# A change to a kernel

A Trainium2 kernel in raw Bass for eight cores. Each change is traced through the code before it is run; then its result is given, and at the end why.

## The inputs

From the reference program:

~~~python
D_MODEL = 1024
BATCH = 8
SEQ = 2048
DEPTH = 4
GRID_W = 64
HEAD_DIM = 64
N_Q_HEADS = 8
N_KV_HEADS = 2
Q_GROUP = N_Q_HEADS // N_KV_HEADS
ATTN_DIM = N_Q_HEADS * HEAD_DIM
KV_DIM = N_KV_HEADS * HEAD_DIM
Q_BLOCK = 128
ROPE_THETA = 10000.0
ROPE_AXIS_DIM = HEAD_DIM // 2
CONV_HEADS = 8
CONV_DIM = CONV_HEADS * HEAD_DIM
IN_DIM = ATTN_DIM + 2 * KV_DIM + 3 * CONV_DIM
MIX_DIM = ATTN_DIM + CONV_DIM
POOL_WINDOWS = (2, 4, 8, 16)
POOL_GROUP = D_MODEL // len(POOL_WINDOWS)
D_FF = 2816
N_EVEN = (DEPTH + 1) // 2
N_ODD = DEPTH // 2
RMS_EPS = 1e-6
kernel_name = "hybrid_attn_shortconv_pool_convffn_encoder"
def setup_inputs(seed: int = 0) -> dict:
    key = jax.random.key(seed)
    ks = jax.random.split(key, 12)
    f32 = jnp.float32
    x = jax.random.normal(ks[0], (BATCH, SEQ, D_MODEL), f32)
    norm_g = 1.0 + 0.05 * jax.random.normal(ks[1], (DEPTH, 4, D_MODEL), f32)
    mix_w_in = jax.random.normal(ks[2], (N_EVEN, D_MODEL, IN_DIM), f32) * D_MODEL ** -0.5
    q_norm_g = 1.0 + 0.05 * jax.random.normal(ks[3], (N_EVEN, HEAD_DIM), f32)
    k_norm_g = 1.0 + 0.05 * jax.random.normal(ks[4], (N_EVEN, HEAD_DIM), f32)
    sconv_w = jax.random.normal(ks[5], (N_EVEN, 3, CONV_DIM), f32) * 3 ** -0.5
    mix_w_out = jax.random.normal(ks[6], (N_EVEN, MIX_DIM, D_MODEL), f32) * MIX_DIM ** -0.5
    pool_w = jax.random.normal(ks[7], (N_ODD, len(POOL_WINDOWS), POOL_GROUP, POOL_GROUP), f32) * POOL_GROUP ** -0.5
    pool_scale = 1.0 + 0.1 * jax.random.normal(ks[8], (N_ODD, D_MODEL), f32)
    ffn_w_up = jax.random.normal(ks[9], (DEPTH, D_MODEL, 2 * D_FF), f32) * D_MODEL ** -0.5
    ffn_conv_w = jax.random.normal(ks[10], (DEPTH, 3, 2 * D_FF), f32) * 3 ** -0.5
    ffn_w_down = jax.random.normal(ks[11], (DEPTH, D_FF, D_MODEL), f32) * D_FF ** -0.5
    return {"x": x, "norm_g": norm_g, "mix_w_in": mix_w_in, "q_norm_g": q_norm_g,
            "k_norm_g": k_norm_g, "sconv_w": sconv_w, "mix_w_out": mix_w_out,
            "pool_w": pool_w, "pool_scale": pool_scale, "ffn_w_up": ffn_w_up,
            "ffn_conv_w": ffn_conv_w, "ffn_w_down": ffn_w_down}
~~~

## The kernel

This version passes the check below. Parts that the changes do not touch are left out, as marked.

~~~python
import itertools
from contextlib import ExitStack
import numpy as np
import concourse.bass as bass
import concourse.mybir as mybir
from concourse.bass_utils import run_bass_kernel_spmd
F32 = mybir.dt.float32
BF16 = mybir.dt.bfloat16
AF = mybir.ActivationFunctionType
ALU = mybir.AluOpType
S = 2048
D = 1024
NCH = 8
DFF = 2816
NFC = 22
DEPTH = 4
# ... lines 17 to 19 left out
SB_END = 229344
GR = 32
PERM64 = np.array([(d + 16) if (d % 32) < 16 else (d - 16) for d in range(64)])
POOL_W = (2, 4, 8, 16)
# ... lines 24 to 27 left out
        self.off = {}
    def add(self, name, ncols):
        self.off[name] = self.n
# ... lines 31 to 47 left out
    for gi in range(4):
# ... lines 49 to 52 left out
PL = make_prm_layout()
def fm(vec, nchunk):
    return np.ascontiguousarray(vec.reshape(nchunk, 128).T)
def pack_prm(norm_g, q_norm_g, k_norm_g, sconv_w, pool_scale, ffn_conv_w):
    prm = np.zeros((128, PL.n), np.float32)
# ... lines 58 to 77 left out
    for o_ in range(2):
        o = PL.off[f"psc{o_}"]
        prm[:, o:o + 8] = fm(pool_scale[o_], 8)
    for gi in range(4):
# ... lines 82 to 113 left out
    for base in (768 + 512, 768 + 1024, 768):
# ... lines 115 to 122 left out
def pack_w_out(w):
    return np.ascontiguousarray(w.reshape(8, 128, 8, 128).transpose(2, 1, 0, 3).reshape(8, 128, 1024))
def pack_w_up(w):
    u = w[:, :DFF].reshape(8, 128, NFC, 128)
    g = w[:, DFF:].reshape(8, 128, NFC, 128)
# ... lines 128 to 134 stand in the diff
    __slots__ = ("ap", "space", "lo", "hi", "p0", "p1")
    def __init__(self, ap, space, lo, hi, p0, p1):
        self.ap, self.space, self.lo, self.hi, self.p0, self.p1 = ap, space, lo, hi, p0, p1
class Buf:
    def __init__(self, t, space, off, ncols, es):
        self.t, self.space, self.off, self.ncols, self.es = t, space, off, ncols, es
    def __call__(self, c0, c1, p0=0, p1=128):
# ... lines 142 to 179 left out
class Prog:
# ... lines 181 to 183 left out
        self.sb_top = SB_BASE
# ... lines 185 to 188 left out
        self.at = {"sb": [[set() for _ in range(nsb)] for _ in range(2)],
                   "ps": [[set() for _ in range(nps)] for _ in range(2)]}
# ... lines 191 to 194 left out
        self.bias = 0
    def alloc(self, ncols, dtype, name=None):
        es = 4 if dtype == F32 else 2
        nbytes = (ncols * es + 31) // 32 * 32
        off = self.sb_top
        self.sb_top += nbytes
        assert self.sb_top <= SB_END, f"SBUF overflow {self.sb_top}"
        self.nbuf += 1
        t = self.nc.alloc_sbuf_tensor_at(f"{name or 'b'}_{self.nbuf}", [128, ncols], dtype, offset=off)
        return Buf(t, "sb", off, ncols, es)
    def alloc_at(self, off, ncols, dtype, name=None):
        es = 4 if dtype == F32 else 2
        self.nbuf += 1
        t = self.nc.alloc_sbuf_tensor_at(f"{name or 'b'}_{self.nbuf}", [128, ncols], dtype, offset=off)
        return Buf(t, "sb", off, ncols, es)
# ... lines 210 to 223 left out
    def add(self, eng, fn, reads=(), writes=(), dma=None, cost=100.0, table=None):
# ... lines 225 to 232 left out
        op.eng = eng
# ... lines 234 to 365 left out
    def emit(self):
        nc = self.nc
        with ExitStack() as st:
# ... lines 369 to 377 left out
            for eng in by_eng:
                seen = {}
                for op in by_eng[eng]:
                    last = {}
                    for p in op.deps:
                        po = self.ops[p]
                        key = ("d", po.dsem) if po.is_dma else ("e", po.eng)
                        at = po.dval if po.is_dma else place[p]
# ... lines 386 to 400 left out
            def run(engname, e):
                for op, last in plan[engname]:
                    need = []
                    for key, (_, p) in last:
                        sem = dsem[key[1]] if key[0] == "d" else esem[key[1]]
                        need.append((sem, self.ops[p].sigval))
# ... lines 407 to 419 left out
            with nc.Block() as block:
                @block.tensor
                def _(e):
                    run("pe", e)
                @block.scalar
                def _(e):
                    run("act", e)
                @block.vector
                def _(e):
                    run("dve", e)
                @block.gpsimd
                def _(e):
                    run("pool", e)
                @block.sync
                def _(e):
# ... lines 435 to 439 left out
    return n
def act_ns(out, ptrs):
    return 110.0 + 90.0 * ptrs + 0.833 * width(out)
def dve_ns(out, psum):
# ... lines 444 to 449 stand in the diff
    def __call__(self, c0, c1, p0=0, p1=128):
        assert 0 <= c0 < c1 <= self.ncols
        return self.parent(self.base + c0, self.base + c1, p0, p1)
class DummyBuf:
    def __call__(self, c0, c1, p0=0, p1=128):
        return View(None, "sb", 0, 0, p0, p1)
class Builder:
    def __init__(self, layers, plan=None):
        self.layers = layers
# ... lines 459 to 462 left out
        P = Prog(nc)
        P.record = plan is None
        self.P = P
        dt = nc.dram_tensor
        self.d_x = dt("xT", [NCH, 128, S], F32, kind="ExternalInput").ap()
        self.d_prm = dt("prm", [128, PL.n], F32, kind="ExternalInput").ap()
        self.d_cos = dt("cosT", [128, S], F32, kind="ExternalInput").ap()
        self.d_sin = dt("sinT", [128, S], F32, kind="ExternalInput").ap()
        self.d_win = dt("w_in", [2, NIN, 128, 1024], F32, kind="ExternalInput").ap()
# ... lines 472 to 478 stand in the diff
        self.xT = P.alloc(NCH * S, F32, "xT")
        self.HW = S + 2
        self.hT = P.alloc(NCH * self.HW, BF16, "hT")
        self.prm = P.alloc(PL.n, F32, "prm")
# ... lines 483 to 506 stand in the diff
    def xt(self, c, t0, t1):
        return self.xT(c * S + t0, c * S + t1)
    def ht(self, c, t0, t1):
        return self.hT(c * self.HW + t0 + 1, c * self.HW + t1 + 1)
# ... lines 511 to 513 left out
    def mm(self, out, lhsT, rhs, start, stop, cost=None):
        self.P.add("pe", lambda e: e.matmul(out.ap, lhsT.ap, rhs.ap, start=start, stop=stop),
                   reads=[lhsT, rhs], writes=[out],
                   cost=max(60.0, 2.5 + width(out) / 2.4) if cost is None else cost)
    def act(self, out, in_, func, bias=None, scale=1.0):
        reads = [in_]
        kw = {}
        if bias is not None:
            reads.append(bias)
            kw["bias"] = bias.ap
        if isinstance(scale, View):
            reads.append(scale)
            kw["scale"] = scale.ap
        else:
            kw["scale"] = float(scale)
        op = self.P.add("act", lambda e: e.activation(out=out.ap, in_=in_.ap, func=func, **kw),
                   reads=reads, writes=[out], cost=act_ns(out, len(reads) - 1), table=TABLE.get(func))
        op.rank = op.idx + self.P.bias + self.act_bias
# ... lines 532 to 535 left out
    def tt(self, eng, out, in0, in1, op):
        self.P.add(eng, lambda e: e.tensor_tensor(out=out.ap, in0=in0.ap, in1=in1.ap, op=op),
                   reads=[in0, in1], writes=[out], cost=self.ew_ns(eng, out, (in0, in1)))
    def stt(self, eng, out, in0, scalar, in1, op0, op1):
        reads = [in0, in1]
        if isinstance(scalar, View):
            reads.append(scalar)
            sc = scalar.ap
        else:
            sc = float(scalar)
        self.P.add(eng, lambda e: e.scalar_tensor_tensor(out=out.ap, in0=in0.ap, scalar=sc, in1=in1.ap, op0=op0, op1=op1),
                   reads=reads, writes=[out], cost=self.ew_ns(eng, out, (in0, in1)) + 40.0)
    def ts(self, eng, out, in0, s1, op0, s2=None, op1=None):
        reads = [in0]
        a1 = s1
        if isinstance(s1, View):
            reads.append(s1)
            a1 = s1.ap
        a2 = s2
        if isinstance(s2, View):
            reads.append(s2)
            a2 = s2.ap
        if op1 is None:
            self.P.add(eng, lambda e: e.tensor_scalar(out=out.ap, in0=in0.ap, scalar1=a1, scalar2=None, op0=op0),
                       reads=reads, writes=[out], cost=self.ew_ns(eng, out, (in0,)))
        else:
            self.P.add(eng, lambda e: e.tensor_scalar(out=out.ap, in0=in0.ap, scalar1=a1, scalar2=a2, op0=op0, op1=op1),
                       reads=reads, writes=[out], cost=self.ew_ns(eng, out, (in0,)))
    def recip(self, out, in_):
        self.P.add("dve", lambda e: e.reciprocal(out=out.ap, in_=in_.ap), reads=[in_], writes=[out], cost=100.0 + 6.37 * width(out))
    def memset(self, eng, out, val):
        self.P.add(eng, lambda e: e.memset(out.ap, val), writes=[out])
    def copy(self, eng, out, in_):
        self.P.add(eng, lambda e: e.tensor_copy(out=out.ap, in_=in_.ap), reads=[in_], writes=[out],
                   cost=self.ew_ns(eng, out, (in_,)))
# ... lines 571 to 573 left out
                   cost=dve_ns(out, False) + 60.0)
    def dma_in(self, queue, out, src_ap, key):
        self.P.add(queue, lambda e: e.dma_start(out=out.ap, in_=src_ap), writes=[out], dma=key,
# ... lines 577 to 592 stand in the diff
    def w_get(self, src_fn, ncols):
        if self.plan is None:
            self.w_reqs.append((src_fn, ncols))
            return self.dummy
        i = self.w_next_get
        self.w_next_get += 1
        assert self.plan[i][1] == ncols
# ... lines 600 to 610 stand in the diff
        while self.w_next_issue < len(self.plan) and self.w_next_issue < self.w_next_get + self.W_AHEAD:
            j = self.w_next_issue
            src_fn, ncols = self.plan[j]
            size = ncols * 2
            lo = self.w_head
            if lo + size > self.WRING_BYTES:
                lo = 0
            hi = lo + size
# ... lines 619 to 623 left out
            buf = self.w_bufcache[key]
            semk = f"w{j % self.W_NSEM}"
            op = self.P.add("pool", (lambda sf, b, n: (lambda e: e.dma_start(out=b(0, n).ap, in_=sf())))(src_fn, buf, ncols),
                            writes=[buf(0, ncols)], dma=semk, cost=ncols * 128 * 2 / 130.0)
            prev = self.w_semlast.get(semk)
# ... lines 629 to 631 left out
            self.w_items[j] = (lo, hi, buf, op)
            self.w_head = hi
            self.w_next_issue += 1
# ... lines 635 to 642 stand in the diff
        self.memset("dve", self.ones(0, 128), 1.0)
        self.memset("dve", self.blk(0, 128), 0.0)
# ... lines 645 to 873 stand in the diff
        def nb():
            turn[0] += 1
            return turn[1][turn[0] % len(turn[1])]
# ... lines 877 to 880 left out
        def win_get(k):
            return self.w_get((lambda e_=e, k_=k: self.d_win[e_, k_]), 1024)
        def proj(bank, wsl, t0, n=512):
# ... lines 884 to 888 left out
        self.P.add("dve", lambda en: en.reduce_max(out=self.cst(2, 3).ap, in_=self.prm(oq, oq + 64).ap,
                                                   axis=mybir.AxisListType.X, apply_absolute_value=True),
                   reads=[self.prm(oq, oq + 64)], writes=[self.cst(2, 3)])
        self.P.add("dve", lambda en: en.reduce_max(out=self.cst(3, 4).ap, in_=self.prm(ok, ok + 64).ap,
                                                   axis=mybir.AxisListType.X, apply_absolute_value=True),
# ... lines 894 to 901 stand in the diff
            self.dma_in("sp", ct(0, 512), self.d_cos[:, t0:t0 + 512], "cos0")
            self.dma_in("sp", stb(0, 512), self.d_sin[:, t0:t0 + 512], "sin0")
        def rope(wsl, tt, gname, j):
# ... lines 905 to 918 stand in the diff
            self.tt("pool", t1(0, 512), t1(0, 512), t2(0, 512), ALU.add)
            if j is not None:
                self.tt("dve", qT(j * S + t0, j * S + t0 + 512), t1(0, 512), r(0, 512), ALU.mult)
# ... lines 922 to 926 left out
        def values(wv, tk):
            b = nb()
            for kc in range(NCH):
                self.mm(self.bank(b, 0, 128), self.ht(kc, tk * 128, tk * 128 + 128),
                        wv(kc * 128, kc * 128 + 128), kc == 0, kc == NCH - 1)
# ... lines 932 to 943 stand in the diff
            wgb = win_get(13 + c)
            for tt in range(4):
# ... lines 946 to 952 stand in the diff
            for tt in range(4):
# ... lines 954 to 965 stand in the diff
            for d in range(NCH):
                wsl = self.w_get((lambda e_=e, d_=d: self.d_wout[e_, d_]), 1024)
                b = ybanks[d % len(ybanks)]
# ... lines 969 to 976 stand in the diff
                    self.copy("dve", evv, self.bank(b))
                    self.tt("pool", sq(0, 512), evv, evv, ALU.mult)
                else:
                    self.act(sq(0, 512), self.bank(b), AF.Square)
                    self.act(evv, self.bank(b), AF.Copy, scale=gv)
                if pend is not None:
                    self.mm(self.bank(sbank), self.ones(0, 128), pend(0, 512), d == 1, False)
                    yield
# ... lines 985 to 991 stand in the diff
                if shadow:
                    self.stt("dve", evv, evv, self.pc(f"g{li}_1", d), r(0, 512), ALU.mult, ALU.mult)
                    self.tt("dve", xv, xv, evv, ALU.add)
                else:
# ... lines 996 to 1002 stand in the diff
                else:
# ... lines 1004 to 1029 stand in the diff
            yield from queries(2)
            have[0] = 2
            yield from conv(2)
# ... lines 1033 to 1035 left out
        def outs():
            while landed[0] < 1:
                yield
            yield from outproj(0, (6,), 7, True, evs[0])
        landed = [0]
        fill = itertools.chain(rest(), outs())
# ... lines 1042 to 1053 stand in the diff
            g = j // 2
            sb0 = (i % 2) * 2
            for hh in range(2):
                p0, p1 = hh * 64, hh * 64 + 64
# ... lines 1058 to 1060 left out
            pt = ptbig[i % 3]
# ... lines 1062 to 1064 left out
        def pv_step(i):
            j, qt, kc = steps[i]
            g = j // 2
            pt = ptbig[i % 3]
# ... lines 1069 to 1079 left out
        for i in range(len(steps) + 1):
            if i < len(steps):
                j, qt, kc = steps[i]
# ... lines 1083 to 1092 left out
            if i >= 1:
                P.bias = -4000
                pv_step(i - 1)
# ... lines 1096 to 1104 stand in the diff
def get_builder(layers):
    key = tuple(layers)
    if key not in _CACHE:
# ... lines 1108 to 1144 left out
~~~

## The check

Each version is built for the chip and then run in the instruction-level simulator with its race detector on. The run must end, and the outputs must be finite and agree with the reference within bounds. A version can fail by a data race, a semaphore race, a deadlock, NaN or inf, wrong values, a read of memory that it has not written, or a refusal by the build. The simulator fills memory that was never written with NaN and refuses most reads of bytes that still belong to an earlier tile. The race detector takes semaphore waits and drains, with what follows from them, as order. Queue order serves between TensorE's matmuls and transposes, except in the row-tile case below; on another engine it does not order a compute instruction's write after an earlier compute instruction's read, whatever the distance. It also counts as data races, when nothing orders them, two engines on one PSUM bank and 32-partition quadrant, reads included; two matmuls from different row tiles of one tiling mode into one bank and quadrant; and two Pool instructions in which different Q7 cores both read or both write the same 16 partitions, the cores being counted from each operand's start partition. A wait on an engine's compute instruction covers its earlier compute instructions. Most reads of SBUF or PSUM bytes last written under another tensor's name are refused, padding included.

## Change 1, to the kernel above

~~~diff
--- before.py
+++ after.py
@@ -128,7 +128,7 @@
     ug = np.stack([u, g], axis=3)
     return np.ascontiguousarray(ug.transpose(2, 1, 0, 3, 4).reshape(NFC, 128, 2048))
 def pack_w_dn(w):
-    return np.ascontiguousarray(w.reshape(NFC, 128, 1024))
+    return np.ascontiguousarray(w.reshape(2, 11, 128, 8, 128).transpose(3, 0, 2, 1, 4).reshape(16, 128, 1408))
 def pack_w_pool(w):
     return np.ascontiguousarray(w.reshape(4, 2, 128, 256).transpose(0, 2, 1, 3).reshape(4, 128, 512))
 class View:
@@ -444,6 +444,7 @@
     return (200.0 if psum else 160.0) + 1.042 * width(out)
 def pool_ns(out):
     return 120.0 + 2.33 * width(out)
+WMAX = 688
 class Sub:
     def __init__(self, parent, base, ncols):
         self.parent, self.base, self.ncols = parent, base, ncols
@@ -472,7 +473,7 @@
         self.d_wout = dt("w_out", [2, 8, 128, 1024], F32, kind="ExternalInput").ap()
         self.d_wpool = dt("w_pool", [2, 4, 128, 512], F32, kind="ExternalInput").ap()
         self.d_wup = dt("w_up", [DEPTH, NFC, 128, 2048], F32, kind="ExternalInput").ap()
-        self.d_wdn = dt("w_dn", [DEPTH, NFC, 128, 1024], F32, kind="ExternalInput").ap()
+        self.d_wdn = dt("w_dn", [DEPTH, 16, 128, 1408], F32, kind="ExternalInput").ap()
         self.d_y = dt("yT", [NCH, 128, S], F32, kind="ExternalOutput").ap()
         pst = nc.alloc_psum_tensor("ps", [128, 4096], F32)
         self.ps = Buf(pst, "ps", 0, 4096, 4)
@@ -483,24 +484,57 @@
         self.ones = P.alloc(128, BF16, "ones")
         self.blk = P.alloc(128, BF16, "blk")
         self.cst = P.alloc(8, F32, "cst")
-        self.sqbig = P.alloc(8 * 512, BF16, "sqb")
-        self.sqb = [Sub(self.sqbig, k * 512, 512) for k in range(8)]
-        self.sqi = 0
-        self.tmp = [P.alloc(512, F32, "tmp") for _ in range(8)]
+        self.pgt = P.alloc(8, F32, "pgt")
+        self.psw = P.alloc(8, F32, "psw")
+        self.hsave = P.alloc(64, F32, "hsave")
         self.w_init()
-        self.tmi = 0
-        self.phase_base = P.sb_top
+        o = P.sb_top
+        self.sq_off = o
+        o += 8192
+        self.tmp_off = o
+        o += 4 * 4 * WMAX + 2 * 4 * WMAX
+        self.act_off = o
+        o += 30720
+        self.ev_off = o
+        o += 8 * 4 * WMAX
+        self.mix_off = o
+        assert o + 8192 <= SB_END, o
+        self.sqr = [P.alloc_at(self.sq_off + k * 2 * WMAX, WMAX, BF16, "sq") for k in range(4)]
+        self.ugr = [P.alloc_at(self.tmp_off + k * 4 * WMAX, WMAX, F32, "ug") for k in range(4)]
+        self.nrr = [P.alloc_at(self.tmp_off + (4 + k) * 4 * WMAX, WMAX, F32, "nr") for k in range(2)]
+        self.evs = [P.alloc_at(self.ev_off + k * 4 * WMAX, WMAX, F32, "ev") for k in range(8)]
+        self.actb = P.alloc_at(self.act_off, NFC * WMAX, BF16, "act")
+        WB = WMAX + 16
+        off = self.mix_off
+        self.rb = P.alloc_at(off, 32 + WMAX, F32, "rb")
+        off += 2880
+        self.hb = [P.alloc_at(off + q * 8 * WB, WB, F32, "hb") for q in range(2)]
+        self.sm = [P.alloc_at(off + q * 8 * WB + 4 * WB, WB, F32, "sm") for q in range(2)]
+        assert off + 16 * WB <= SB_END
+        self.turn = {}
         self.uid = 0
         self.act_bias = 0
+        self.store_out = False
+        self.out_ops = []
+        self.side = None
+        self.light = False
+        self.ev_free = NCH
         self.build()
+    def nxt(self, name, of):
+        k = self.turn.get(name, -1) + 1
+        self.turn[name] = k
+        return of[k % len(of)]
+    def unit(self, u, h, off=0):
+        ap = self.ps.t[0:128, u * 1024:(u + 1) * 1024].rearrange("p (a c) -> p a c", a=2)[:, :, off:off + h]
+        return View(ap, "ps", u * 4096, u * 4096 + 4096, 0, 128)
+    def two(self, v):
+        return View(v.ap.rearrange("p (a c) -> p a c", a=2), v.space, v.lo, v.hi, v.p0, v.p1)
+    def pair(self, u, n, buf):
+        if n <= 512:
+            return self.bank(2 * u, 0, n), buf(0, n)
+        return self.unit(u, n // 2), self.two(buf(0, n))
     def bank(self, b, c0=0, c1=512, p0=0, p1=128):
         return self.ps(b * 512 + c0, b * 512 + c1, p0, p1)
-    def nsq(self):
-        self.sqi = (self.sqi + 1) % len(self.sqb)
-        return self.sqb[self.sqi]
-    def ntmp(self):
-        self.tmi = (self.tmi + 1) % len(self.tmp)
-        return self.tmp[self.tmi]
     def pc(self, name, c=0):
         o = PL.off[name] + c
         return self.prm(o, o + 1)
@@ -577,16 +611,15 @@
                    cost=width(out) * 128 * 4 / 180.0)
     def dma_out(self, queue, dst_ap, in_, key):
         return self.P.add(queue, lambda e: e.dma_start(out=dst_ap, in_=in_.ap), reads=[in_], dma=key, cost=width(in_) * 128 * 4 / 180.0)
-    WRING_BYTES = 18432
-    W_AHEAD = 6
-    W_NSEM = 8
+    WRING_BYTES = 17920
+    W_AHEAD = 10
+    W_NSEM = 12
     def w_init(self):
         self.wbase = self.P.alloc(self.WRING_BYTES // 2, BF16, "wring")
         self.w_reqs = []
         self.w_next_get = 0
         self.w_next_issue = 0
         self.w_head = 0
-        self.w_dead = 0
         self.w_items = {}
         self.w_bufcache = {}
         self.w_semlast = {}
@@ -600,11 +633,10 @@
         self.w_fill()
         assert i in self.w_items, "weight ring too small for live set"
         return self.w_items[i][2]
-    def w_release(self):
+    def w_release(self, buf):
         if self.plan is None:
             return
-        self.w_dead = self.w_next_get
-        for k in [k for k in self.w_items if k < self.w_dead]:
+        for k in [k for k in self.w_items if k < self.w_next_get and self.w_items[k][2] is buf]:
             del self.w_items[k]
         self.w_fill()
     def w_fill(self):
@@ -635,8 +667,6 @@
     def build(self):
         P = self.P
         self.dma_in("sp", self.prm(0, PL.n), self.d_prm, "prm")
-        self.store_out = False
-        self.out_ops = []
         for tt in range(4):
             for c in range(NCH):
                 self.dma_in("sp", self.xt(c, tt * 512, tt * 512 + 512), self.d_x[c][:, tt * 512:tt * 512 + 512], f"x{tt}_{c}")
@@ -645,229 +675,254 @@
         self.memset("dve", self.blk(0, 64, 0, 64), 1.0)
         self.memset("dve", self.blk(64, 128, 64, 128), 1.0)
         self.memset("dve", self.cst(0, 1), EPS)
+        for c in range(NCH):
+            self.memset("pool", self.hT(c * self.HW, c * self.HW + 1), 0.0)
+            self.memset("pool", self.hT(c * self.HW + S + 1, c * self.HW + S + 2), 0.0)
         for li in self.layers:
-            P.sb_top = self.phase_base
             if li % 2 == 0:
                 self.attn_mixer(li)
-            else:
-                self.pool_mixer(li)
-            P.sb_top = self.phase_base
+                self.pool_setup(li + 1)
             self.ffn(li)
+        self.drain()
         fin = P.add("sp", None)
         fin.deps = [o.idx for o in self.out_ops]
         if self.plan is not None:
             P.emit()
-    def x_rstd(self, t0, n, statbank, out=None):
+    def pull(self, k):
+        while k > 0 and self.side is not None:
+            k -= 1
+            if next(self.side, 0) == 0:
+                self.side = None
+    def drain(self):
+        while self.side is not None:
+            self.pull(64)
+    def stat_mm(self, u, sq, n, first, last):
+        if n <= 512:
+            self.mm(self.bank(2 * u, 0, n), self.ones(0, 128), sq(0, n), first, last)
+            return
+        h = n // 2
+        for a in range(2):
+            self.mm(self.bank(2 * u + a, 0, h), self.ones(0, 128), sq(a * h, a * h + h), first, last)
+    def rstd(self, u, n, out):
+        pv, t = self.pair(u, n, self.nxt("nr", self.nrr))
+        self.act(t, pv, AF.Ln, bias=self.cst(0, 1), scale=1.0 / D)
+        self.act(out, View(t.ap if n <= 512 else t.ap.rearrange("p a c -> p (a c)"), t.space, t.lo, t.hi, 0, 128), AF.Exp, scale=-0.5)
+    def x_stat(self, u, x0, n):
         for c in range(NCH):
-            sq = self.nsq()
-            xv = self.xt(c, t0, t0 + n)
-            self.act(sq(0, n), xv, AF.Square)
-            self.mm(self.bank(statbank, 0, n), self.ones(0, 128), sq(0, n), c == 0, c == NCH - 1)
-        return self.rsqrt_bank(statbank, n, 1.0 / D, out=out)
-    def rsqrt_bank(self, statbank, n, scale, out=None):
-        ln = self.ntmp()
-        self.act(ln(0, n), self.bank(statbank, 0, n), AF.Ln, bias=self.cst(0, 1), scale=scale)
-        if out is not None:
-            self.act(out, ln(0, n), AF.Exp, scale=-0.5)
-            return None
-        r = self.ntmp()
-        self.act(r(0, n), ln(0, n), AF.Exp, scale=-0.5)
-        return r
-    def prenorm_pads(self):
+            sq = self.nxt("sq", self.sqr)
+            self.act(sq(0, n), self.xt(c, x0, x0 + n), AF.Square)
+            self.stat_mm(u, sq, n, c == 0, c == NCH - 1)
+            yield 1
+    def prenorm(self, gname, x0, n, u=3):
+        yield from self.x_stat(u, x0, n)
+        r = self.nxt("nr", self.nrr)
+        self.rstd(u, n, r(0, n))
+        yield 1
         for c in range(NCH):
-            self.memset("pool", self.hT(c * self.HW, c * self.HW + 1), 0.0)
-            self.memset("pool", self.hT(c * self.HW + S + 1, c * self.HW + S + 2), 0.0)
-    def prenorm_tile(self, gname, tt):
-        t0 = tt * 512
-        r = self.x_rstd(t0, 512, 6 + (tt % 2))
-        for c in range(NCH):
-            self.stt("dve", self.ht(c, t0, t0 + 512), self.xt(c, t0, t0 + 512),
-                     self.pc(gname, c), r(0, 512), ALU.mult, ALU.mult)
-    def prenorm_to_hT(self, gname):
-        self.prenorm_pads()
-        for tt in range(4):
-            self.prenorm_tile(gname, tt)
-    def post_evac(self, ybank, n, d, gname, scale=None, on_act=False, comb=None):
-        evv = self.ev[d](0, n)
-        sq = self.nsq()
-        if scale is None:
-            self.act(sq(0, n), self.bank(ybank, 0, n), AF.Square)
-            if on_act:
-                self.act(evv, self.bank(ybank, 0, n), AF.Copy, scale=self.pc(gname, d))
-            else:
-                self.ts("dve", evv, self.bank(ybank, 0, n), self.pc(gname, d), ALU.mult)
-        else:
-            self.act(sq(0, n), self.bank(ybank, 0, n), AF.Square, scale=scale)
-            if on_act:
-                self.act(evv, self.bank(ybank, 0, n), AF.Copy, scale=comb)
-            else:
-                self.ts("dve", evv, self.bank(ybank, 0, n), self.pc(gname, d), ALU.mult, scale, ALU.mult)
-        return sq
-    def post_apply(self, statbank, t0, n):
-        r = self.rsqrt_bank(statbank, n, 1.0 / D)
+            self.stt("dve", self.ht(c, x0, x0 + n), self.xt(c, x0, x0 + n), self.pc(gname, c), r(0, n), ALU.mult, ALU.mult)
+            yield 1
+    def evac(self, u, d, n, su, gain, scale=None, last=None):
+        sq = self.nxt("sq", self.sqr)
+        pv, sv = self.pair(u, n, sq)
+        self.act(sv, pv, AF.Square, scale=1.0 if scale is None else scale)
+        pv, ev = self.pair(u, n, self.evs[d])
+        self.act(ev, pv, AF.Copy, scale=gain)
+        self.stat_mm(su, sq, n, d == 0, d == NCH - 1)
+    def post(self, su, x0, n, store=False):
+        r = self.nxt("nr", self.nrr)
+        self.rstd(su, n, r(0, n))
+        yield 1
+        self.ev_free = 0
         for d in range(NCH):
-            evv = self.ev[d](0, n)
-            self.tt("dve", evv, evv, r(0, n), ALU.mult)
-            xv = self.xt(d, t0, t0 + n)
-            self.tt("dve", xv, xv, evv, ALU.add)
-            if self.store_out:
-                self.out_ops.append(self.dma_out("sp", self.d_y[d][:, t0:t0 + n], xv, f"y{t0}_{d}"))
-    def pool_mixer(self, li):
-        P = self.P
+            ev = self.evs[d](0, n)
+            xv = self.xt(d, x0, x0 + n)
+            self.tt("dve", ev, ev, r(0, n), ALU.mult)
+            yield 1
+            self.tt("dve" if store and d % 2 else "pool", xv, xv, ev, ALU.add)
+            self.ev_free = d + 1
+            yield 1
+            if store:
+                self.out_ops.append(self.dma_out("sp", self.d_y[d][:, x0:x0 + n], xv, f"y{x0}_{d}"))
+    def pool_setup(self, li):
         o = li // 2
-        PADW = 8
-        W = S + 2 * PADW
-        self.ev = [P.alloc(512, F32, "ev") for _ in range(8)]
-        hf = [P.alloc(W, F32, "hf") for _ in range(2)]
-        sa = [P.alloc(W, F32, "sa")]
-        sb = [P.alloc(W, F32, "sb")]
-        rfull = P.alloc(S, F32, "rfull")
-        pgt = P.alloc(8, F32, "pgt")
         po_, go_ = PL.off[f"psc{o}"], PL.off[f"g{li}_1"]
-        self.tt("dve", pgt(0, 8), self.prm(po_, po_ + 8), self.prm(go_, go_ + 8), ALU.mult)
-        for b in hf:
-            self.memset("pool", b(0, PADW), 0.0)
-            self.memset("pool", b(PADW + S, W), 0.0)
-        for tt in range(4):
-            self.x_rstd(tt * 512, 512, 6 + (tt % 2), out=rfull(tt * 512, tt * 512 + 512))
+        for gi in range(4):
+            self.ts("dve", self.psw(2 * gi, 2 * gi + 2), self.prm(po_ + 2 * gi, po_ + 2 * gi + 2), 1.0 / POOL_W[gi], ALU.mult)
+        self.tt("dve", self.pgt(0, 8), self.psw(0, 8), self.prm(go_, go_ + 8), ALU.mult)
+    OB = (0, 680, 1364, 2048)
+    def pool_part(self, li, k, b0, b1):
+        o = li // 2
+        n = b1 - b0
+        o0, o1 = self.OB[k], self.OB[k + 1]
+        m = o1 - o0
+        rb, hb, sm = self.rb, self.hb, self.sm
+        if k > 0:
+            q = self.pool_n
+            self.copy("dve", rb(0, 32), rb(q, q + 32))
+        self.pool_n = n
+        yield from self.x_stat(3, b0, n)
+        self.rstd(3, n, rb(32, 32 + n))
+        yield 1
         for c in range(NCH):
             gi = c // 2
             w = POOL_W[gi]
-            h = hf[c % 2]
-            A = sa[0]
-            B = sb[0]
-            for hh in range(2):
-                t0 = hh * 1024
-                self.stt("dve", h(PADW + t0, PADW + t0 + 1024), self.xt(c, t0, t0 + 1024), self.pc(f"g{li}_0", c),
-                         rfull(t0, t0 + 1024), ALU.mult, ALU.mult)
-            def lvl(dst, src, lo, hi, s0, s1, eng):
-                half = (lo + hi) // 2
-                for (a, b_) in ((lo, half), (half, hi)):
-                    self.tt(eng, dst(a + PADW, b_ + PADW), src(a + s0 + PADW, b_ + s0 + PADW),
-                            src(a + s1 + PADW, b_ + s1 + PADW), ALU.add)
-            lvl(A, h, -7, S + 7, -1, 0, "dve")
-            cur = A
-            if w >= 4:
-                lvl(B, A, -6, S + 6, -1, 1, "dve")
-                cur = B
-            if w >= 8:
-                lvl(A, B, -4, S + 4, -2, 2, "dve")
-                cur = A
-            if w >= 16:
-                lvl(B, A, 0, S, -4, 4, "dve")
-                cur = B
-            nl = w // 2
-            ol = PL.off[f"pfl{gi}"]
-            self.tt("dve", cur(PADW, PADW + nl), cur(PADW, PADW + nl), self.prm(ol, ol + nl), ALU.mult)
+            h, A = hb[c % 2], sm[c % 2]
+            t1 = min(o1 + 8, b1)
+            def at(buf, a, b):
+                return buf(a - o0 + 8, b - o0 + 8)
+            if k == 0:
+                self.memset("pool", h(0, 8), 0.0)
+            else:
+                self.copy("pool", h(0, 8), self.hsave(c * 8, c * 8 + 8))
+            if k == 2:
+                self.memset("pool", h(8 + m, 16 + m), 0.0)
+            self.stt("dve", at(h, o0, t1), self.xt(c, o0, t1), self.pc(f"g{li}_0", c),
+                     rb(o0 - b0 + 32, t1 - b0 + 32), ALU.mult, ALU.mult)
+            yield 1
+            if k < 2:
+                self.copy("pool", self.hsave(c * 8, c * 8 + 8), at(h, o1 - 8, o1))
+            eng = "dve" if c % 2 else "pool"
+            ext = {2: (0,), 4: (1, 0), 8: (3, 2, 0), 16: (7, 6, 4, 0)}[w]
+            move = 0
+            for lv, e in enumerate(ext):
+                lo, hi = o0 - e, o1 + e
+                if lv == 0:
+                    self.tt(eng, at(A, lo, hi), at(h, lo - 1, hi - 1), at(h, lo, hi), ALU.add)
+                    self.act(at(h, o0, o1), at(h, o0, o1), AF.Copy, scale=float(w))
+                else:
+                    d = 1 << (lv - 1)
+                    self.tt(eng, at(A, lo - move - d, hi - move - d), at(A, lo - move - d, hi - move - d),
+                            at(A, lo - move + d, hi - move + d), ALU.add)
+                    move += d
+                yield 1
+            if k == 0:
+                nl = w // 2
+                ol = PL.off[f"pfl{gi}"]
+                self.tt("dve", at(A, -move, nl - move), at(A, -move, nl - move), self.prm(ol, ol + nl), ALU.mult)
             nr = w // 2 - 1
-            if nr > 0:
+            if k == 2 and nr > 0:
                 orr = PL.off[f"pfr{gi}"]
-                self.tt("dve", cur(PADW + S - nr, PADW + S), cur(PADW + S - nr, PADW + S), self.prm(orr, orr + nr), ALU.mult)
-            for hh in range(2):
-                t0 = hh * 1024
-                self.stt("dve", self.ht(c, t0, t0 + 1024), cur(PADW + t0, PADW + t0 + 1024), 1.0 / w,
-                         h(PADW + t0, PADW + t0 + 1024), ALU.mult, ALU.subtract)
-        yb = 0
-        wp = [self.w_get((lambda o_=o, g_=gi: self.d_wpool[o_, g_]), 512) for gi in range(4)]
-        for tt in range(4):
-            t0 = tt * 512
-            sb_ = 6 + (tt % 2)
-            pend = None
-            for d in range(NCH):
-                gi, dd = d // 2, d % 2
-                b = yb % 6
-                yb += 1
-                for cc in range(2):
-                    self.mm(self.bank(b), wp[gi](cc * 256 + dd * 128, cc * 256 + dd * 128 + 128),
-                            self.ht(2 * gi + cc, t0, t0 + 512), cc == 0, cc == 1)
-                sq = self.post_evac(b, 512, d, f"g{li}_1", scale=self.pc(f"psc{o}", d), on_act=True, comb=pgt(d, d + 1))
-                if pend is not None:
-                    self.mm(self.bank(sb_), self.ones(0, 128), pend[0](0, 512), pend[1] == 0, False)
-                pend = (sq, d)
-            self.mm(self.bank(sb_), self.ones(0, 128), pend[0](0, 512), False, True)
-            self.post_apply(sb_, t0, 512)
-        self.w_release()
-        self.prenorm_to_hT(f"g{li}_2")
+                self.tt("dve", at(A, S - nr - move, S - move), at(A, S - nr - move, S - move), self.prm(orr, orr + nr), ALU.mult)
+            self.tt("pool", self.ht(c, o0, o1), at(A, o0 - move, o1 - move), at(h, o0, o1), ALU.subtract)
+            yield 1
+        hm = m // 2
+        for gi in range(4):
+            wp = self.w_get((lambda o_=o, g_=gi: self.d_wpool[o_, g_]), 512)
+            for dd in range(2):
+                d = 2 * gi + dd
+                u = self.nxt("unit", self.ring)
+                for a in range(2):
+                    for cc in range(2):
+                        self.mm(self.bank(2 * u + a, 0, hm), wp(cc * 256 + dd * 128, cc * 256 + dd * 128 + 128),
+                                self.ht(2 * gi + cc, o0 + a * hm, o0 + a * hm + hm), cc == 0, cc == 1)
+                self.evac(u, d, m, 3, self.pgt(d, d + 1), scale=self.psw(d, d + 1))
+                yield 1
+            self.w_release(wp)
+        yield from self.post(3, o0, m)
+        yield from self.prenorm(f"g{li}_2", o0, m)
     def ffn(self, li):
-        P = self.P
-        self.store_out = (li == self.layers[-1])
-        self.ev = [P.alloc(512, F32, "ev") for _ in range(8)]
-        actb = P.alloc(NFC * 1024, BF16, "act")
         fo = PL.off[f"fcw{li}"]
+        odd = li % 2 == 1
+        cuts = (0, 688, 1372, 2048)
+        heads = (0, 686, 1370, 2048)
+        last = li == self.layers[-1]
         def cw(tap, ch):
             return self.prm(fo + tap * 44 + ch, fo + tap * 44 + ch + 1)
-        tiles = [(0, 342), (342, 342), (684, 340)]
-        pair = 0
-        pend_tail = [None]
-        for hf in range(2):
-            base = hf * 1024
+        def after(k):
+            x0, n = cuts[k], cuts[k + 1] - cuts[k]
+            yield from self.post(2, x0, n, store=last)
+            if last:
+                return
+            if odd:
+                yield from self.prenorm(f"g{li + 1}_0", heads[k], heads[k + 1] - heads[k])
+            else:
+                yield from self.pool_part(li + 1, k, cuts[k], cuts[k + 1])
+        for k in range(3):
+            x0, n = cuts[k], cuts[k + 1] - cuts[k]
+            h = n // 2
+            self.ring = (0, 1, 2)
+            late = None
             for c in range(NFC):
                 wsl = self.w_get((lambda l_=li, c_=c: self.d_wup[l_, c_]), 2048)
-                for (st_, n) in tiles:
-                    t0 = base + st_
-                    bu = (pair % 3) * 2
-                    bg = bu + 1
-                    pair += 1
-                    for kc in range(NCH):
-                        self.mm(self.bank(bu, 0, n + 2), wsl(kc * 256, kc * 256 + 128), self.ht(kc, t0 - 1, t0 + n + 1),
-                                kc == 0, kc == NCH - 1)
-                    for kc in range(NCH):
-                        self.mm(self.bank(bg, 0, n + 2), wsl(kc * 256 + 128, kc * 256 + 256), self.ht(kc, t0 - 1, t0 + n + 1),
-                                kc == 0, kc == NCH - 1)
-                    tu = self.ntmp()
-                    tg = self.ntmp()
-                    gl = self.ntmp()
-                    self.act(tu(0, n), self.bank(bu, 1, n + 1), AF.Copy, scale=cw(1, c))
-                    self.act(tg(0, n), self.bank(bg, 1, n + 1), AF.Copy, scale=cw(1, NFC + c))
-                    self.stt("dve", tu(0, n), self.bank(bu, 0, n), cw(0, c), tu(0, n), ALU.mult, ALU.add)
-                    self.stt("dve", tg(0, n), self.bank(bg, 0, n), cw(0, NFC + c), tg(0, n), ALU.mult, ALU.add)
-                    self.stt("dve", tu(0, n), self.bank(bu, 2, n + 2), cw(2, c), tu(0, n), ALU.mult, ALU.add)
-                    self.stt("dve", tg(0, n), self.bank(bg, 2, n + 2), cw(2, NFC + c), tg(0, n), ALU.mult, ALU.add)
-                    if pend_tail[0] is not None:
-                        pend_tail[0]()
-                    def tail(gl=gl, tg=tg, tu=tu, n=n, c=c, st_=st_):
-                        self.act(gl(0, n), tg(0, n), AF.Gelu_apprx_tanh)
-                        self.tt("pool", actb(c * 1024 + st_, c * 1024 + st_ + n), gl(0, n), tu(0, n), ALU.mult)
-                    pend_tail[0] = tail
-                self.w_release()
-            if pend_tail[0] is not None:
-                pend_tail[0]()
-                pend_tail[0] = None
-            for t2 in range(2):
-                a0 = t2 * 512
-                t0 = base + a0
-                for c in range(NFC):
-                    wsl = self.w_get((lambda l_=li, c_=c: self.d_wdn[l_, c_]), 1024)
-                    for d in range(NCH):
-                        self.mm(self.bank(d), wsl(d * 128, d * 128 + 128), actb(c * 1024 + a0, c * 1024 + a0 + 512),
-                                c == 0, c == NFC - 1)
-                    self.w_release()
-                prev = None
-                first = True
-                for d in (7, 0, 1, 2, 3, 4, 5, 6):
-                    sq = self.post_evac(d, 512, d, f"g{li}_3")
-                    if prev is not None:
-                        self.mm(self.bank(7), self.ones(0, 128), prev(0, 512), first, False)
-                        first = False
-                    prev = sq
-                self.mm(self.bank(7), self.ones(0, 128), prev(0, 512), False, True)
-                self.post_apply(7, t0, 512)
+                got = []
+                for ug in range(2):
+                    u = self.nxt("unit", self.ring)
+                    for a in range(2):
+                        t0 = x0 + a * h
+                        for kc in range(NCH):
+                            self.mm(self.bank(2 * u + a, 0, h + 2), wsl(kc * 256 + ug * 128, kc * 256 + ug * 128 + 128),
+                                    self.ht(kc, t0 - 1, t0 + h + 1), kc == 0, kc == NCH - 1)
+                    t = self.nxt("ug", self.ugr)
+                    t2 = self.two(t(0, n))
+                    ch = c + ug * NFC
+                    self.act(t2, self.unit(u, h, 1), AF.Copy, scale=cw(1, ch))
+                    self.stt("dve", t2, self.unit(u, h, 0), cw(0, ch), t2, ALU.mult, ALU.add)
+                    self.stt("dve", t2, self.unit(u, h, 2), cw(2, ch), t2, ALU.mult, ALU.add)
+                    got.append(t)
+                    self.pull(1 if self.light else 2)
+                self.w_release(wsl)
+                if late is not None:
+                    late()
+                def late(tu=got[0], tg=got[1], c=c):
+                    self.act(tg(0, n), tg(0, n), AF.Gelu_apprx_tanh)
+                    self.tt("pool", self.actb(c * n, c * n + n), tg(0, n), tu(0, n), ALU.mult)
+            late()
+            for d in range(NCH):
+                u = d % 2
+                self.ring = (1 - u,)
+                for q in range(2):
+                    wsl = self.w_get((lambda l_=li, i_=2 * d + q: self.d_wdn[l_, i_]), 1408)
+                    for c in range(11):
+                        cc = q * 11 + c
+                        for a in range(2):
+                            self.mm(self.bank(2 * u + a, 0, h), wsl(c * 128, c * 128 + 128),
+                                    self.actb(cc * n + a * h, cc * n + a * h + h), cc == 0, cc == NFC - 1)
+                    self.w_release(wsl)
+                    self.pull(4)
+                while self.side is not None and self.ev_free <= d:
+                    self.pull(1)
+                self.evac(u, d, n, 2, self.pc(f"g{li}_3", d))
+            self.drain()
+            self.side = after(k)
+            self.ev_free = 0
+            self.pull(1)
+            self.light = odd
     def attn_mixer(self, li):
         P = self.P
         e = li // 2
-        self.prenorm_to_hT(f"g{li}_0")
-        qT = P.alloc(4 * S, BF16, "qT")
-        kT = P.alloc(2 * S, BF16, "kT")
+        A = self.act_off
+        qT = P.alloc_at(A, 4 * S, BF16, "qT")
+        kT = P.alloc_at(A + 16384, 2 * S, BF16, "kT")
+        ct = P.alloc_at(A + 24576, 512, F32, "cos")
+        stb = P.alloc_at(A + 26624, 512, F32, "sin")
+        convT = P.alloc_at(self.ev_off, 4 * S, BF16, "convT")
+        z = P.alloc_at(self.ev_off + 16384, S + 2, F32, "z")
         VW = 16 * 2 * 128
-        vaug = P.alloc(VW, BF16, "vaug")
-        convT = P.alloc(4 * S, BF16, "convT")
-        late = P.sb_top
-        z = P.alloc(S + 2, F32, "z")
-        ct = P.alloc(512, F32, "cos")
-        stb = P.alloc(512, F32, "sin")
-        P.sb_top = late
-        evs = [[P.alloc(512, F32, "ev") for _ in range(8)], [P.alloc_at(kT.off + k * 2048, 512, F32, "ev") for k in range(8)]]
+        V = self.ev_off + 24608
+        vaug = P.alloc_at(V, VW, BF16, "vaug")
+        assert V + 10240 <= SB_END and A + 30720 <= self.ev_off
+        offs = [A + 24576, A + 26624, A + 28672] + [self.ev_off + 16384 + 2048 * k for k in range(4)] + [V + 8192]
+        ev0 = [P.alloc_at(v, 512, F32, "ev") for v in offs]
+        offs = [A + 16384 + 2048 * k for k in range(4)] + [V + 2048 * k for k in range(4)]
+        ev1 = [P.alloc_at(v, 512, F32, "ev") for v in offs]
+        evs = [ev0, ev1]
+        small = [P.alloc_at(self.tmp_off + 2048 * k, 512, F32, "tmp") for k in range(8)]
+        num, den = small[0], small[1]
+        ptbig = [P.alloc_at(self.sq_off + 2048 * k, 1024, BF16, "pt") for k in range(3)]
+        sq2 = [P.alloc_at(self.sq_off + 6144 + 1024 * k, 512, BF16, "sq") for k in range(2)]
         so = PL.off[f"scw{e}"]
+        early = small[:5] + [ev0[2], ev0[7]]
+        tmps = [early]
+        def ntmp():
+            return self.nxt("tmp", tmps[0])
+        def nsq():
+            return self.nxt("sq2", sq2)
+        def rsq(bank, scale):
+            ln = ntmp()
+            self.act(ln(0, 512), self.bank(bank), AF.Ln, bias=self.cst(0, 1), scale=scale)
+            r = ntmp()
+            self.act(r(0, 512), ln(0, 512), AF.Exp, scale=-0.5)
+            return r
         fill_banks = (6, 7)
         lead_banks = (0, 1, 2, 3, 4, 5)
         turn = [0, lead_banks]
@@ -894,8 +949,6 @@
                    reads=[self.prm(ok, ok + 64)], writes=[self.cst(3, 4)])
         self.tt("dve", self.cst(1, 2), self.cst(2, 3), self.cst(3, 4), ALU.mult)
         self.ts("dve", self.cst(1, 2), self.cst(1, 2), -8.0, ALU.mult)
-        self.memset("pool", z(0, 1), 0.0)
-        self.memset("pool", z(S + 1, S + 2), 0.0)
         self.memset("pool", vaug(0, VW), 1.0)
         def tables(tt):
             t0 = tt * 512
@@ -905,14 +958,14 @@
             t0 = tt * 512
             b1, b3 = nb(), nb()
             yield from proj(b1, wsl, t0)
-            sq = self.nsq()
+            sq = nsq()
             self.act(sq(0, 512), self.bank(b1), AF.Square)
-            t1 = self.ntmp()
-            t2 = self.ntmp()
+            t1 = ntmp()
+            t2 = ntmp()
             self.ts("dve", t1(0, 512), self.bank(b1), self.pc(gname), ALU.mult)
             self.mm(self.bank(b3), self.blk(0, 128), sq(0, 512), True, True)
             yield
-            r = self.rsqrt_bank(b3, 512, 1.0 / 64)
+            r = rsq(b3, 1.0 / 64)
             self.shuffle(t2(0, 512), t1(0, 512))
             self.tt("dve", t1(0, 512), t1(0, 512), ct(0, 512), ALU.mult)
             self.tt("pool", t2(0, 512), t2(0, 512), stb(0, 512), ALU.mult)
@@ -932,12 +985,13 @@
             for g in range(2):
                 o = (tk * 2 + g) * 128
                 self.act(vaug(o, o + 64), self.bank(b, g * 64, g * 64 + 64), AF.Copy)
-        def queries(tt):
-            tables(tt)
+        def queries(tt, load=True):
+            if load:
+                tables(tt)
             for j in range(4):
                 wm = win_get(j)
                 yield from rope(wm, tt, f"gq{e}", j)
-                self.w_release()
+                self.w_release(wm)
         def conv(c):
             wgc = win_get(5 + c)
             wci = win_get(9 + c)
@@ -946,7 +1000,7 @@
                 t0 = tt * 512
                 b1, b2 = nb(), nb()
                 yield from proj(b1, wgc, t0)
-                g = self.ntmp()
+                g = ntmp()
                 self.copy("dve", g(0, 512), self.bank(b1))
                 yield from proj(b2, wci, t0)
                 self.tt("dve", z(1 + t0, 1 + t0 + 512), self.bank(b2), g(0, 512), ALU.mult)
@@ -954,12 +1008,13 @@
                 t0 = tt * 512
                 b3 = nb()
                 yield from proj(b3, wgb, t0)
-                t = self.ntmp()
+                t = ntmp()
                 self.ts("dve", t(0, 512), z(1 + t0, 1 + t0 + 512), self.prm(so + 4 + c, so + 4 + c + 1), ALU.mult)
                 self.stt("dve", t(0, 512), z(t0, t0 + 512), self.prm(so + c, so + c + 1), t(0, 512), ALU.mult, ALU.add)
                 self.stt("dve", t(0, 512), z(t0 + 2, t0 + 514), self.prm(so + 8 + c, so + 8 + c + 1), t(0, 512), ALU.mult, ALU.add)
                 self.tt("dve", convT(c * S + t0, c * S + t0 + 512), self.bank(b3), t(0, 512), ALU.mult)
-            self.w_release()
+            for w in (wgc, wci, wgb):
+                self.w_release(w)
         def outproj(tt, ybanks, sbank, shadow, ev):
             t0 = tt * 512
             pend = None
@@ -969,8 +1024,8 @@
                 for kc in range(NCH):
                     self.mm(self.bank(b), wsl(kc * 128, kc * 128 + 128), mixT(kc, t0, t0 + 512), kc == 0, kc == NCH - 1)
                     yield
-                self.w_release()
-                sq = self.nsq()
+                self.w_release(wsl)
+                sq = nsq()
                 evv = ev[d](0, 512)
                 gv = self.pc(f"g{li}_1", d)
                 if shadow:
@@ -985,7 +1040,7 @@
                 pend = sq
             self.mm(self.bank(sbank), self.ones(0, 128), pend(0, 512), False, True)
             yield
-            r = self.rsqrt_bank(sbank, 512, 1.0 / D)
+            r = rsq(sbank, 1.0 / D)
             for d in range(NCH):
                 evv = ev[d](0, 512)
                 xv = self.xt(d, t0, t0 + 512)
@@ -996,7 +1051,7 @@
                     self.tt("dve", evv, evv, r(0, 512), ALU.mult)
                     self.tt("pool", xv, xv, evv, ALU.add)
             for c in range(NCH):
-                sq = self.nsq()
+                sq = nsq()
                 xv = self.xt(c, t0, t0 + 512)
                 if shadow:
                     self.tt("pool", sq(0, 512), xv, xv, ALU.mult)
@@ -1004,26 +1059,38 @@
                     self.act(sq(0, 512), xv, AF.Square)
                 self.mm(self.bank(sbank), self.ones(0, 128), sq(0, 512), c == 0, c == NCH - 1)
                 yield
-            r = self.rsqrt_bank(sbank, 512, 1.0 / D)
+            r = rsq(sbank, 1.0 / D)
             for c in range(NCH):
                 self.stt("dve", self.ht(c, t0, t0 + 512), self.xt(c, t0, t0 + 512),
                          self.pc(f"g{li}_2", c), r(0, 512), ALU.mult, ALU.mult)
         def drain(it):
             for _ in it:
                 pass
-        wk = win_get(4)
-        wv = win_get(17)
         for tt in range(4):
+            if li == self.layers[0]:
+                drain(self.prenorm(f"g{li}_0", tt * 512, 512, u=3))
+            elif tt == 2:
+                self.drain()
+            if tt == 2:
+                tmps[0] = small[2:]
+                self.memset("pool", z(0, 1), 0.0)
+                self.memset("pool", z(S + 1, S + 2), 0.0)
+            wk = win_get(4)
+            wv = win_get(17)
             tables(tt)
-            drain(rope(wk, tt, f"gk{e}", None))
+            for _ in rope(wk, tt, f"gk{e}", None):
+                self.pull(1)
             for tk in range(tt * 4, tt * 4 + 4):
                 values(wv, tk)
-        self.w_release()
-        drain(queries(0))
+                self.pull(2)
+            self.w_release(wk)
+            self.w_release(wv)
+            if tt < 2:
+                for _ in queries(tt, False):
+                    self.pull(1)
         turn[1] = fill_banks
         have = [0]
         def rest():
-            yield from queries(1)
             have[0] = 1
             yield from conv(0)
             yield from conv(1)
@@ -1042,12 +1109,6 @@
         steps = [(j, qt, kc) for qt in range(4) for j in range(4) for kc in range(16)]
         RATE = 2.75
         credit = [0.0]
-        ptbig = [Sub(self.sqbig, k * 1024, 1024) for k in range(3)]
-        self.sqb = [Sub(self.sqbig, k * 512, 512) for k in range(6, 8)]
-        num = P.alloc_at(self.tmp[0].off, 512, F32, "num")
-        den = P.alloc_at(self.tmp[1].off, 512, F32, "den")
-        tmps = self.tmp
-        self.tmp = tmps[2:]
         self.act_bias = -8000
         def qk_step(i):
             j, qt, kc = steps[i]
@@ -1096,9 +1157,6 @@
                 P.bias = 0
         drain(fill)
         self.act_bias = 0
-        self.tmp = tmps
-        self.sqb = [Sub(self.sqbig, k * 512, 512) for k in range(8)]
-        self.prenorm_pads()
         for tt in range(1, 4):
             drain(outproj(tt, (0, 1, 2, 3, 4), 5 + tt % 3, False, evs[tt % 2]))
 _CACHE = {}
~~~

### Trace

1. Hunks in order.
- `pack_w_dn` now gives 16 blocks of 128 by 1408, and `d_wdn` has the same shape.
- `WMAX = 688` is new.
- `__init__` drops `sqbig`, `tmp` and `phase_base` and fixes regions at `sq_off`, `tmp_off`, `act_off`, `ev_off` and `mix_off`. It adds `pgt`, `psw`, `hsave`, `rb`, `hb`, `sm` and the two-bank helpers `unit`, `two`, `pair`.
- The weight ring shrinks to 17920 bytes, with 10 ahead and 12 semaphores. `w_release` takes a buffer.
- `build` sets the hT pads once and runs side work through `pull` and `drain`.
- The pool mixer becomes `pool_part`, run as side work of the FFN.
- The FFN uses three tiles of 688, 684 and 676 columns.
- Attention overlays the fixed regions and pulls side work in its lead.

2. Down weights. `w.reshape(2, 11, 128, 8, 128)` has axes q, c, p, d, m, and the transpose gives d, q, p, c, m. Block 2d+q holds chunk c at column c*128. The loop reads `wsl(c * 128, c * 128 + 128)` with `cc = q * 11 + c`, which agrees.

3. Region sizes.
- sq: 4*1376 = 5504. Attention uses three tiles of 2048 and two of 1024, exactly 8192.
- tmp: 6*2752 = 16512 against 8*2048 = 16384.
- act: 22*688*2 = 30272 against 30720. In attention, qT ends at 16384, kT at 24576 and the tables at 28672; `ev0[2]` ends at 30720.
- ev: 8*2752 = 22016.
- mix: 2880 + 16*704 = 14144, so the end is `ev_off`+36160; vaug plus `ev0[7]` end at `ev_off`+34848.

4. Total. xT 65536 and hT 32800 make 98336. prm, counted from the names in use, is about 982 columns, or 3936 bytes. ones, blk and cst add 544, the new small tiles 320, the ring 17920: 121056. Adding 8192 + 16512 + 30720 + 36160 gives 212640. `SB_BASE` and the prm layout are left out. With a base of 16384 the end is 229024, 320 bytes under 229344. `assert off + 16 * WB <= SB_END` would catch an excess. This stays a small risk that the print cannot remove.

5. Up projection, k=0: h=344, matmuls of 346 columns into banks 2u and 2u+1, within 512. `unit(u, h, 0/1/2)` reads columns up to 346, all written. Its View covers u*4096 to +4096 bytes, both banks, so another engine's use is seen as a conflict. ACT and DVE read two banks in one instruction, which the Trainium skill's page of advanced details allows on trn2. Each DVE op has only one PSUM tensor input.

6. Does the four-slot `ugr` ring survive the delayed `late`? Chunk c takes two slots, chunk c+1 the other two, and `late` of c is recorded before chunk c+2 takes a slot. `actb(c * n, ...)` uses the same n in the down loop. This is consistent.

7. PSUM units between main and side work. In the up phase the ring is (0,1,2) and side statistics sit in unit 3. In the down phase main accumulates in u=d%2, its statistics in unit 2, and the side takes `self.ring = (1 - u,)`. A side evacuation holds no unit across a yield. Unit 2 is read by `rstd` in `self.pull(1)` right after `after(k)` is made, before the next up tile is recorded. No accumulation group is cut.

8. Can main evacuation overwrite `evs` while `pool_part` uses them? After the first `post`, `ev_free` is 8, so the guard does not hold during the pool's own evacuations. Count the yields: post 17, x_stat 8, rstd 1, chunks 8*2+20 = 36, evacuations 8, post 17, making 87; prenorm adds 17. Pulls before the down phase: 1 + 22*2*2 = 89, since `light` is False in an even layer and in the first tile of the following odd one. So the second post has ended at 87, just before main's evacuations. Where `light` is True the side work is only 17+17 = 34 yields against 45 pulls. The order holds by two pulls.

9. hT halos. Even k=1 reads from 687 while `pool_part` 0 writes 0..680; even k=2 reads from 1371 while part 1 writes 680..1364. Odd k=0 reads to 688, and part 1, drained before, covers that; part 2 then writes from 1364. Odd k=1 reads 687..1372 while prenorm writes 0..686; odd k=2 reads from 1371 while it writes 686..1370. No tile loses an input it still needs. The pads are written only by the initial memsets.

10. Pool window. Part 1: o0=680, b0=688, so `rb` starts at index 24. The copied `rb(688,720)` is the rstd of x 656..688, which is right. `hsave` stores 672..680 before the scaling by w, and the next part copies it into `h(0, 8)` before rewriting it. The x columns 680..688 are still unpooled, as part 0 updated 0..680 only. At k=2 the right pad is zeroed: m=684, columns 692..700, inside 704.

11. In-place levels. For w=16: level 0 covers o0-7..o1+7 and reads h from index 0. Level 1 writes over in0 with `move` 1, level 2 gives 3, level 3 gives 7; the last output starts at o0-7, index 1. in1 lies ahead by 2d, so ascending order reads each element before overwriting it. These are fp32 `tensor_tensor` ops, which the skill's VectorE page excludes from the two-port mode that breaks overlaps. Main and edge factors use the same shift. Then A - w*h, scaled by psc/w, equals the old formula, and `pgt` carries psw times the gain.

12. Attention over live side work (layer 2). Side uses `nrr` at tmp+11008, `sqr` below sq+5504, `evs` below ev+22016 and unit 3. The lead uses `small[:5]` to 10240, `ev0[2]`, `ev0[7]`, `sq2` from 6144 and banks 0..5: disjoint. z, which overlaps `evs`, is touched at `tt == 2`, after `self.drain()`. hT for tt 0 and 1 reaches 1024, below 1370. In layer 0, prenorm's `nrr` does overlap `small[5:]` at tt 3, but each prenorm is recorded complete before rope writes there, and every tile is written before its own read. Dependencies come from byte ranges, whose code is left out.

13. `ev0` takes ct, stb and z bytes, but `itertools.chain(rest(), outs())` finishes queries and conv first. `ev1` takes kT and vaug after the fill ends.

14. Weight ring: wp, 1024 bytes, lives for two side yields, about one main get of 4096. Conv holds 6144. With wrap waste 17920 suffices. Store keys number 24 where there were 32.

15. Forecast: no fault stands on the printed lines. The riskiest new access is the pool evacuation into `evs` beside the FFN's, closed by `self.pull(1 if self.light else 2)` giving 89 pulls against 87. The remaining doubt is the space total and the unseen builder lines. A pass is expected.

Verdict before the run: it passes the check (chance of passing: 80 in 100).

### Result

The version passed the check. It also gave the right result on a Trainium2 chip.

## Why change 1 passed

A near version read memory that it had not written, or went out of bounds:

~~~text
RuntimeError: Attempt to read data for sbuf tensor psw_8_50 (id: 13) accessed memory that's uninitialized
~~~

From that version to this one:

~~~diff
--- before.py
+++ after.py
@@ -682,6 +682,5 @@
             if li % 2 == 0:
                 self.attn_mixer(li)
-            else:
-                self.pool_setup(li)
+                self.pool_setup(li + 1)
             self.ffn(li)
         self.drain()
~~~

The fragile point is when `psw` and `pgt` are written. For k = 0 and 1, `after(k)` in an even layer runs `self.pool_part(li + 1, k, ...)` inside that layer's own `ffn`: the first part is recorded among the up-projection chunks of `ffn(0)`'s second tile. Its `evac` reads `scale=self.psw(d, d + 1)` in the `Square` and then `pgt` in the `Copy`.

The line that keeps this right is `self.pool_setup(li + 1)`, placed in the even branch before `self.ffn(li)`. So layer 1's gains exist before `ffn(0)` starts. Layer 3's are written after `attn_mixer(2)`, when all of layer 1's pool parts are past: the last was drained in `ffn(1)`.

The near version called `pool_setup(li)` under `else`, after `ffn(0)` had already recorded two pool parts. Its message names `psw` as uninitialized. The `Square` in `evac` is the first reader in recorded order, which fits, though the message does not name the instruction. Layer 3's first two parts would then have taken layer 1's gains (not run).

The deciding rule is the check's: most reads of never-written memory fail. That the write must be recorded first is inferred from the recording order and `op.deps`; the lines that make the dependencies are left out.

The trace in hindsight. Right forecast, but the deciding order was not examined: step 11 says "`pgt` carries psw times the gain" without asking who writes `psw` and `pgt` before the side work reads them. Step 15 named `evs` as the riskiest access instead.

Step 8 is false in "The order holds by two pulls": main's first `evac` also follows two `self.pull(4)`, so 97 pulls stand against 87, a margin of ten. Its 89 before the down phase is right. Its "`light` is False in an even layer" misses layer 2's first tile, where `ffn(1)` has left it True; no side work is live there, so the count stands.

Step 11's in-place argument cites only VectorE, while even chunks run on Pool (`eng = "dve" if c % 2 else "pool"`); the result agrees with it.

Step 4 guessed `SB_BASE` and the parameter width; the build accepting the version settles the space. Steps 12 to 14 rested partly on left-out lines.

To carry over. When a layer's work is moved into the previous layer's loop as side work, check that the setup of its small constant tiles moves ahead of that loop too, and that it does not overwrite values an earlier layer's side work still reads.
